# A change to a kernel

A Trainium2 kernel in raw Bass. Each change is traced through the code before it is run; then its result is given, and at the end why.

## The inputs

From the reference program:

~~~python
D_MODEL = 1024
BATCH = 1
SEQ = 256
DEPTH = 2
N_META = 16
DEEPNORM_ALPHA = (2 * DEPTH) ** 0.25
DEEPNORM_BETA = (8 * DEPTH) ** -0.25
LN_EPS = 1e-5
RG_WIDTH = 1344
RG_BLOCKS = 8
RG_BLOCK_W = RG_WIDTH // RG_BLOCKS
RG_CONV_W = 4
RG_C = 8.0
GLA_HEADS = 4
GLA_DK = D_MODEL // 2 // GLA_HEADS
GLA_DV = D_MODEL // GLA_HEADS
GLA_QK = GLA_HEADS * GLA_DK
GLA_VD = GLA_HEADS * GLA_DV
GLA_RANK = 16
GLA_TAU = 16.0
GLA_CHUNK = 64
GLA_PAD = (-N_META) % GLA_CHUNK
D_FF = 3584
N_EXPERTS = 8
TOP_K = 2
N_REC = (DEPTH + 1) // 2
N_GLA = DEPTH // 2
DEPTH_2 = 1
CHUNK = 64
Q_BLOCK = 128
EPS = 1e-6
MLA_HEADS = 8
MLA_NOPE = 64
MLA_ROPE = 32
MLA_QK = MLA_NOPE + MLA_ROPE
MLA_V = 64
MLA_Q_LORA = 384
MLA_KV_LORA = 256
ROPE_THETA = 10000.0
DIFF_HEADS = 4
DIFF_HEAD_DIM = 64
DIFF_V = 2 * DIFF_HEAD_DIM
REL_BUCKETS = 32
REL_MAX_DIST = 128
MIX_WIDTH = MLA_HEADS * MLA_V + DIFF_HEADS * DIFF_V
IN_WIDTH = sum(IN_WIDTHS)
IN_SPLITS = np.cumsum(IN_WIDTHS)[:-1].tolist()
N_GROUPS = 4
def setup_inputs(seed=0):
    out = dict(first_inputs(seed))
    for name, value in second_inputs(seed + 1).items():
        if name != "x":
            out[name + "_2"] = value
    return out
def setup_inputs(seed=0):
    import zlib
    import numpy as np
    out = dict(_drawn_inputs(seed))
    spreads = {}
    factors = {'rg_b_gates': 8.0,
     'gla_b_gate': 3.771,
     'gla_norm_g': 8.0,
     'b_ada_2': 2.726,
     'norm1_g_2': 6.603,
     'mla_cq_g_2': 8.0,
     'mla_ckv_g_2': 8.0,
     'mla_q_g_2': 8.0,
     'mla_k_g_2': 8.0,
     'diff_q_g_2': 8.0,
     'diff_k_g_2': 8.0,
     'lambda_q1_2': 8.0,
     'lambda_k1_2': 7.549,
     'lambda_q2_2': 8.0,
     'lambda_k2_2': 5.703,
     'diff_subln_g_2': 4.345,
     'norm2_g_2': 2.77,
     'b_rg_2': 7.099,
     'b_re_2': 8.0}
    for name, (base, spread) in spreads.items():
        noise = np.random.default_rng([zlib.crc32(name.encode()), seed]).standard_normal(out[name].shape)
        drawn = base * np.exp(spread * noise) if base else spread * noise
        out[name] = __import__('jax').numpy.asarray(drawn.astype(out[name].dtype))
    for name, factor in factors.items():
        out[name] = (out[name] * factor).astype(out[name].dtype)
    return out
~~~

## The kernel

This version passes the check below. Parts that the changes do not touch are left out, as marked.

~~~python
from contextlib import ExitStack
import math
import numpy as np
import concourse.bass as bass
from concourse import mybir
F32 = mybir.dt.float32
F32R = mybir.dt.float32r
I32 = mybir.dt.int32
U32 = mybir.dt.uint32
ALU = mybir.AluOpType
ACT = mybir.ActivationFunctionType
AX = mybir.AxisListType
ALPHA = (2 * 2) ** 0.25
LN_EPS = 1e-5
RMS_EPS = 1e-6
# ... lines 16 to 21 stand in the diff
         (8, 24), (12, 25), (16, 26), (23, 27), (32, 28), (46, 29), (64, 30), (91, 31)]
TILES = [(2, 16, 0), (0, 128, 16), (1, 128, 144)]
XTILES = [(0, 128, 16), (1, 128, 144)]
QTILES = [(0, 128, 0), (1, 128, 128)]
C_ID, C_CM, C_SM, C_AM, C_IF, C_UP, C_IO, C_END = 0, 128, 256, 528, 912, 928, 1056, 1312
# ... lines 27 to 40 left out
class Sig:
    counting = True
    def __init__(self, sem):
        self.s, self.n, self.value = sem, 0, {}
    def up(self, *keys, by=1):
        self.n += by
        for key in keys:
            self.value[key] = self.n
        return by
    def label(self, key):
        self.value[key] = self.n
    def at(self, *key):
        return 1 if Sig.counting else self.value[key]
class Banks:
    def __init__(self, ps):
        self.ps, self.of = ps, {}
        self.again()
    def again(self):
        self.turn, self.back = 0, [()] * 8
    def take(self, e, *key):
        while self.back[self.turn] is None:
            self.turn = (self.turn + 1) % 8
        i = self.turn
        self.turn = (i + 1) % 8
        for sig, *mark in self.back[i]:
            e.wait_ge(sig.s, sig.at(*mark))
        self.back[i] = None
        assert not Sig.counting or key not in self.of, key
        self.of[key] = i
        return self.ps[i]
    def give(self, key, *backs):
        self.back[self.of[key]] = backs
    def __call__(self, *key):
        return self.ps[self.of[key]]
class Count:
    def __getattr__(self, name):
        return self.step
    def step(self, *args, **more):
# ... lines 79 to 83 left out
class Stream:
    def __init__(self, raw, hi, lo, pe):
        self.raw, self.hi, self.lo, self.pe = raw, hi, lo, pe
        self.chunks, self.split, self.index, self.stop = [], [], {}, None
    def add(self, key, rows, n, pieces, split=True, zero=False):
        i = len(self.chunks)
        if split:
            self.split.append(i)
# ... lines 92 to 98 stand in the diff
    sem = lambda name: ctx.enter_context(nc.semaphore(name))
    sb = lambda name, shape, dt=F32: ctx.enter_context(nc.sbuf_tensor(name, shape, dt))
    pe, act, dve, pool = (Sig(sem(f"s_{n}_done")) for n in ("pe", "act", "dve", "pool"))
    bank = Banks([ctx.enter_context(nc.psum_tensor(f"ps{i}", [128, 512], F32)) for i in range(8)])
    landed = {n: Sig(sem(f"s_{n}_in")) for n in (
        "ident", "x", "vec", "row", "cst", "ln0", "ln1", "ln2", "ln3", "rw1", "rw2", "wgu", "bgr", "ngb", "pos0", "pos1",
# ... lines 105 to 112 stand in the diff
    st = sb("st", [128, 8, 2, 6])
    mv = sb("mv", [128, 3, 2])
    rs = sb("rs", [128, 2, 32])
# ... lines 116 to 119 left out
    gates = sb("gates", [128, 2, 16])
    masks = sb("masks", [128, 2, 16])
    gw = sb("gw", [128, 2, 64])
    gi = sb("gi", [128, 2, 8], U32)
    colA = sb("colA", [128, 128])
    colB = sb("colB", [128, 18])
# ... lines 126 to 134 stand in the diff
    def by_blocks(w, j, p):
        return lambda s: [(s.rearrange("p (i n) -> p i n", i=2), w[2 * p * j:2 * p * j + 2 * p, :].rearrange("(i p) n -> p i n", p=p))]
# ... lines 137 to 140 left out
        for _ in range(n):
            j = next(n_ada)
            M.add(("ada", j), 128, CW, by_rows(w_ada, 256 * j, 8, 256), split=False)
    def gate_pieces(j):
        def pieces(s):
            v = s.rearrange("p (g k n) -> p g k n", g=2, k=3)
            a, b = wgt[:, 2 * j].rearrange("g c n -> c g n"), wgt[:, 2 * j + 1].rearrange("g c n -> c g n")
            return [(v[0:112, :, 0, 0:168], a[0:112]), (v[0:56, :, 1, 0:168], a[112:168]),
                    (v[56:112, :, 1, 168:336], b[0:56]), (v[0:112, :, 2, 168:336], b[56:168])]
# ... lines 150 to 174 left out
    for nm, o in (("gv", 1024), ("gr", 2048)):
# ... lines 176 to 181 left out
    def moe_order(ne, F):
        if F > 512:
            return [(x, e_) for e_ in range(ne) for x in "ud"]
        return [("u", 0)] + [y for e_ in range(ne) for y in [("u", e_ + 1)] * (e_ + 1 < ne) + [("d", e_)]]
    def plan_moe(S, key, ne, F, f):
        for what, e_ in moe_order(ne, F):
# ... lines 188 to 196 left out
    f1 = lambda e_: (d["moe_w_in"][0, e_][:, 0:3584], d["moe_w_in"][0, e_][:, 3584:7168], d["moe_w_out"][0, e_])
    f2 = lambda e_: (d["w_gate_2"][0, e_], d["w_up_2"][0, e_], d["w_down_2"][0, e_])
# ... lines 199 to 206 left out
    for j in range(5, 8):
        M.add(("wi", j), 128, CW, by_rows(w_i2, 256 * j, 8, 256))
# ... lines 209 to 215 stand in the diff
            self.S = Stream([Sig(sem(f"s_{key}_raw{i}_in")) for i in range(NRAW)], Sig(sem(f"s_{key}_hi")),
                            Sig(sem(f"s_{key}_lo")), self.pe)
            plan_moe(self.S, key, ne, F, f)
            self.bank = Banks(bank.ps)
        def again(self):
            self.S.again()
# ... lines 222 to 232 stand in the diff
        phase_ctx[0].close()
        phase_ctx[0] = ExitStack()
        at[0] += 1
    def ph(name, shape, dt=F32):
        return phase_ctx[0].enter_context(nc.sbuf_tensor(f"{name}_{at[0]}", shape, dt))
    vT = ph("vT", [112, 12, 8])
    sp = ph("sp", [112, 6, 12])
# ... lines 240 to 244 left out
    I = ph("I", [112, 12, T])
# ... lines 246 to 270 left out
    def moe_tiles(F):
        return dict(hh=ph("hh", [128, 2, 1024], F32R), hl=ph("hl", [128, 2, 1024], F32R),
                    ah=ph("ah", [128, max(F // 128, 8), 128], F32R), al=ph("al", [128, max(F // 128, 8), 128], F32R),
                    sg=ph("sg", [128, 2, 512]), sel=ph("sel", [128, 2, 2, 128], F32R),
                    selT=ph("selT", [128, 4 if F == 512 else 3, 2, 128], F32R), gs=ph("gs", [128, 4]),
                    yh=ph("yh", [128, 1024], F32R), yl=ph("yl", [128, 1024], F32R),
                    y=ph("y", [128, 2, 1024]), rk=ph("rk", [128, 2, 16]), one=ph("one", [128, 128]), cnt=ph("cnt", [128, 2]))
    w1 = moe_tiles(3584)
# ... lines 279 to 288 left out
    hn = sb("hn", [128, 2, 1024])
# ... lines 290 to 306 left out
    rk16 = ph("rk16", [128, 2, 8])
# ... lines 308 to 316 stand in the diff
    def mm3(e, o, lh, ll, rh, rl, start, stop):
# ... lines 318 to 320 left out
    def weights(e, S, key):
        i = S.index[key]
        _, rows, n, _, s, _ = S.chunks[i]
        if s is None:
            e.wait_ge(S.raw[i % NRAW].s, S.raw[i % NRAW].at(i))
            return raw[0:rows, i % NRAW, 0:n]
        e.wait_ge(S.lo.s, S.lo.at(s))
        return whi[0:rows, s % NSPL, 0:n], wlo[0:rows, s % NSPL, 0:n]
    def used(S, key):
# ... lines 330 to 334 left out
        _, rows, n, _, _, _ = S.chunks[i]
# ... lines 336 to 343 left out
        _, rows, n, _, _, _ = S.chunks[i]
# ... lines 345 to 369 left out
    def act_turn(e, key, tiles, nk, hi, gain=None, shift=None, tmp=None):
# ... lines 371 to 390 left out
    def dve_turn(e, key, tiles, nk, hi, lo, gain=None, shift=None, tmp=None):
# ... lines 392 to 404 left out
                e.scalar_tensor_tensor(ol, p, gain(k), oh.bitcast(F32), ALU.mult, ALU.subtract).then_inc(dve.s, dve.up((key, "lo", k)))
            else:
                e.tensor_tensor(ol, x, oh.bitcast(F32), ALU.subtract).then_inc(dve.s, dve.up((key, "lo", k)))
# ... lines 408 to 413 left out
        for _ in range(3):
# ... lines 415 to 421 left out
        for key in keys:
# ... lines 423 to 464 left out
    def dve_ln(e, key, tiles, ready, s, n_split, sums=True):
# ... lines 466 to 474 left out
        for t, n, _ in tiles:
# ... lines 476 to 478 left out
        for t, n, _ in tiles:
# ... lines 480 to 485 left out
        for _ in range(n_split):
            split_lo(e, M, s)
            s += 1
        for t, n, _ in tiles:
# ... lines 490 to 497 left out
        sig = landed[f"ln{i}"]
# ... lines 499 to 504 left out
        for t, n, _ in tiles:
# ... lines 506 to 508 left out
        for t, n, _ in tiles:
# ... lines 510 to 527 left out
        sig = landed["vec"]
        for o, n, s in ((0, 4, d["rg_conv_w"][0]), (4, 1, d["rg_conv_b"]), (5, 2, d["rg_b_gates"][0]), (7, 1, d["rg_lambda"])):
            e.dma_start(vec[o:o + n, :], s).then_inc(sig.s, sig.up(("all",), by=16))
        sig = landed["row"]
# ... lines 532 to 607 left out
        e.tensor_scalar(sp[:, 5, :], sp[:, 5, :], 4.0, None, ALU.mult).then_inc(dve.s, dve.up(("sp",)))
# ... lines 609 to 705 left out
        for _ in range(2):
# ... lines 707 to 725 left out
        for _ in range(2):
# ... lines 727 to 771 left out
        for _ in range(2):
# ... lines 773 to 879 left out
    on = vt
# ... lines 881 to 900 left out
    def pe_chan(e, key, j, first=None):
# ... lines 902 to 909 left out
    def pe_tokm(e, key, j, tiles, n, tx=None):
# ... lines 911 to 919 left out
    def pe_rows_out(e, key, acc, tiles, tx, between=(None,) * 4):
# ... lines 921 to 949 left out
        for hh in range(4):
# ... lines 951 to 1015 left out
        for _ in range(2):
# ... lines 1017 to 1023 left out
        e.activation(fl(E1), fl(lg), ACT.Exp, scale=1.0 / 16).then_inc(act.s, act.up(("E1",)))
        e.activation(fl(E2), fl(lg), ACT.Exp, scale=-1.0 / 16).then_inc(act.s, act.up(("E2",)))
        e.activation(fl(E3), fl(bb), ACT.Exp, scale=1.0 / 16).then_inc(act.s, act.up(("E3",)))
        e.wait_ge(dve.s, dve.at("dec2"))
        e.activation(fl(E4), fl(lg), ACT.Exp, scale=1.0 / 16).then_inc(act.s, act.up(("E4",)))
# ... lines 1029 to 1035 left out
        for key, tiles, dst, f in (("gv", TILES, vt, ACT.Copy), ("gr", XTILES, rt, ACT.Silu)):
# ... lines 1037 to 1045 left out
        for _ in range(2):
# ... lines 1047 to 1053 left out
        for _ in range(2):
# ... lines 1055 to 1065 left out
        for _ in range(2):
# ... lines 1067 to 1071 left out
        for hh in range(4):
# ... lines 1073 to 1079 left out
        for hh in range(4):
            e.tensor_tensor_scan(bb[:, hh, :], cst[:, C_SM:C_SM + T], lg[:, hh, :], 0.0, ALU.mult, ALU.add).then_inc(dve.s, dve.up())
        e.wait_ge(dve.s, dve.n)
        for hh in range(4):
# ... lines 1084 to 1088 left out
        for hh in range(4):
# ... lines 1090 to 1131 left out
                        e.tensor_copy(o, a).then_inc(dve.s, dve.up(("S", ch, pr)))
# ... lines 1133 to 1156 left out
        for _ in range(2):
# ... lines 1158 to 1175 left out
    PARTS = [("h", 0), ("l", 0), ("h", 1), ("l", 1)]
    def pe_moe_ranks(e, C, w, ne):
        p = C.bank.take(e, "rank", ne)
        up = cst[:, C_UP:C_UP + 128]
        e.matmul(p[:, 0:ne], up, masks[:, 0, 0:ne], start=True, stop=True)
        e.matmul(p[:, 16:16 + ne], up, masks[:, 1, 0:ne], start=True, stop=False)
        e.matmul(p[:, 16:16 + ne], w["one"][:, :], masks[:, 0, 0:ne], start=False, stop=True)
# ... lines 1183 to 1195 stand in the diff
        Y = {(t, q): bk.take(e, key, "Y", t, q) for t in range(2) for q in range(2)}
        steps = gather_steps(F)
        def choose_sel(x):
            sel = w["sel"][:, x % 2]
            p = bk.take(e, key, "sel", x)
            e.wait_ge(C.dve.s, C.dve.at(key, "sel", x))
            for t in range(2):
                e.transpose(p[:, 128 * t:128 * t + 128], sel[:, t, :].bitcast(F32), idn)
            for t in range(2):
                ins = e.matmul(p[:, 256:257], sel[:, t, :].bitcast(F32), gates[:, t, x:x + 1], start=t == 0, stop=t == 1)
            ins.then_inc(C.pe.s, C.pe.up((key, "sel", x)))
            bk.give((key, "sel", x), (C.act, key, "gs", x))
        def part(x, i):
            hl, q = PARTS[i]
            src, sel = w["hh" if hl == "h" else "hl"], w["sel"][:, x % 2]
# ... lines 1211 to 1225 left out
        def turn(x, j):
            n = nj * x + j
            p = bk.take(e, key, "turn", x, j)
            e.wait_ge(C.dve.s, C.dve.at(key, "mul", x, j))
            for i in range(4):
                ins = e.transpose(p[:, 128 * i:128 * i + 128], w["sg"][:, n % 2, 128 * i:128 * i + 128], idn)
            ins.then_inc(C.pe.s, C.pe.up((key, "turn", x, j)))
            bk.give((key, "turn", x, j), (C.dve, key, "act", x, j))
        def scatter(x, t):
            if t == 0:
                e.wait_ge(C.dve.s, C.dve.at(key, "yl", x, 1))
            for q in range(2):
                for n in ("yh", "yl"):
                    ins = e.matmul(Y[t, q][:, :], w["selT"][:, x % ns, t, :], w[n][:, 512 * q:512 * q + 512],
                                   start=(x == 0 and n == "yh"), stop=(x == ne - 1 and n == "yl"))
            ins.then_inc(C.pe.s, C.pe.up((key, "scat", x, t)))
# ... lines 1242 to 1311 left out
    def act_moe(e, C, key, ne, F, w, s, extra=None):
        ne, nf, nj, nb, ns = moe_shape(ne, F)
        S, bk = C.S, C.bank
        steps = gather_steps(F)
        def choose_sel(x):
            p = bk(key, "sel", x)
            e.wait_ge(C.pe.s, C.pe.at(key, "sel", x))
            if x >= ns:
                e.wait_ge(C.pe.s, C.pe.at(key, "scat", x - ns, 1))
            e.activation(w["selT"][:, x % ns].rearrange("p t n -> p (t n)"), p[:, 0:256], ACT.Copy).then_inc(C.act.s, C.act.up())
            if x >= ns:
                e.wait_ge(C.dve.s, C.dve.at(key, "yl", x - ns, 1))
            e.activation(w["gs"][:, x % ns:x % ns + 1], p[:, 256:257], ACT.Copy).then_inc(C.act.s, C.act.up((key, "gs", x)))
        def part(x, i):
            hl, q = PARTS[i]
            if hl == "l" and nb == 2:
                return
            u = 128 * (x % 2)
            e.wait_ge(C.pe.s, C.pe.at(key, "part", x, i))
            e.activation((xh if hl == "h" else xl)[:, 4 * q:4 * q + 4, u:u + 128],
                         bk(key, "part", x, i)[:, :].rearrange("p (k n) -> p k n", k=4), ACT.Copy).then_inc(
                             C.act.s, C.act.up((key, "part", x, i)))
# ... lines 1334 to 1341 left out
        def turn(x, j):
            o = nf * (x % nb) + 4 * j
            e.wait_ge(C.pe.s, C.pe.at(key, "turn", x, j))
            if x >= nb:
                e.wait_ge(C.pe.s, C.pe.at(key, "D", x - nb))
            e.activation(w["ah"][:, o:o + 4, :].rearrange("p k n -> p (k n)"), bk(key, "turn", x, j)[:, :], ACT.Copy).then_inc(
                C.act.s, C.act.up((key, "ah", x, j)))
# ... lines 1349 to 1402 left out
    def dve_moe(e, C, key, ne, F, w, s, r=0, into=None, extra=None):
        ne, nf, nj, nb, ns = moe_shape(ne, F)
        S, bk = C.S, C.bank
        steps = gather_steps(F)
        def choose(x):
            if x >= ne:
                return
            if x >= 2:
                e.wait_ge(C.pe.s, C.pe.at(key, "part", x - 2, 3))
            for t in range(2):
                e.tensor_scalar(w["sel"][:, x % 2, t, :], cst[:, C_IO + 128 * r:C_IO + 128 * r + 128], w["rk"][:, t, x:x + 1],
                                masks[:, t, x:x + 1], ALU.is_equal, ALU.mult).then_inc(C.dve.s, C.dve.up((key, "sel", x)))
        def part(x, i):
            hl, q = PARTS[i]
            if hl == "h" or nb == 1:
                return
            u = 128 * (x % 2)
            e.wait_ge(C.pe.s, C.pe.at(key, "part", x, i))
            e.tensor_copy(xl[:, 4 * q:4 * q + 4, u:u + 128], bk(key, "part", x, i)[:, :].rearrange("p (k n) -> p k n", k=4)).then_inc(
                C.dve.s, C.dve.up((key, "part", x, i)))
# ... lines 1423 to 1428 left out
        def turn(x, j):
            o = nf * (x % nb) + 4 * j
            e.wait_ge(C.act.s, C.act.at(key, "ah", x, j))
            oh, ol = (w[n][:, o:o + 4, :].rearrange("p k n -> p (k n)") for n in ("ah", "al"))
            e.tensor_tensor(ol, bk(key, "turn", x, j)[:, :], oh.bitcast(F32), ALU.subtract).then_inc(C.dve.s, C.dve.up((key, "act", x, j)))
# ... lines 1434 to 1461 left out
                        e.scalar_tensor_tensor(w["yl"][:, o], bk(key, "D", x, q)[:, :], gs, w["yh"][:, o].bitcast(F32),
                                               ALU.mult, ALU.subtract).then_inc(C.dve.s, C.dve.up((key, "yl", x, q)))
# ... lines 1464 to 1499 left out
    def wait_every(e, C, mark):
        for sig in (C.pe, C.act, C.dve):
            e.wait_ge(sig.s, sig.at(mark))
    def moe_again(e, C, key, ne, F, w, flag, engine, into=None):
        wait_every(e, main, "round_" + key)
        e.wait_ge(pool.s, pool.at("round_" + key))
        with e.If(e.value_load(flag[0:1, 0:1], min_val=0, max_val=1) != 0):
# ... lines 1507 to 1516 left out
            elif engine == "dve":
                for s in range(NSPL):
                    split_lo(e, C.S, s)
# ... lines 1520 to 1534 stand in the diff
        for t, _, cc in QTILES:
            for k in range(8):
                if t == 0:
                    e.wait_ge(dve.s, dve.at(tx, "lo", k))
                ins = mm3(e, p[:, 32 * t:32 * t + n], xh[:, k, cc:cc + 128], xl[:, k, cc:cc + 128], rwh[:, k, 0:n], rwl[:, k, 0:n],
                          k == 0, k == 7)
        ins.then_inc(pe.s, pe.up((key, "logits")))
        bank.give((key, "logits"), (dve, key, "logits"))
    logits = lambda key, n: bank(key, "logits")[:, 0:64].rearrange("p (t n) -> p t n", t=2)[:, :, 0:n]
# ... lines 1544 to 1561 left out
    def dve_top2_gates(e, key, n):
# ... lines 1563 to 1569 left out
        e.tensor_tensor(masks[:, :, 0:n], masks[:, :, 0:n], gw[:, :, 16:16 + n], ALU.add).then_inc(dve.s, dve.up((key, "masks")))
# ... lines 1571 to 1574 left out
        e.tensor_tensor(gates[:, :, 0:n], gates[:, :, 0:n], gw[:, :, 0:n], ALU.add).then_inc(dve.s, dve.up((key, "gates")))
    bcast = lambda nm: d[nm].partition_broadcast(128)
    def pe_route1(e):
        pe_router(e, "m1", 8, "rw1", "x4")
        e.wait_ge(dve.s, dve.at("m1", "one"))
        e.wait_ge(dve.s, dve.at("m1", "masks"))
        pe_moe_ranks(e, main, w1, 8)
        e.wait_ge(dve.s, dve.at("m1", "gates"))
        e.wait_ge(dve.s, dve.at("m1", "hl"))
# ... lines 1584 to 1601 stand in the diff
            e.wait_ge(s.s, s.at("end_gla"))
        for t in range(2):
            sig = landed[f"pos{t}"]
            e.dma_start(pi[:, t:t + 1], d["positions_2"][0, 128 * t:128 * t + 128].rearrange("(p a) -> p a", a=1)).then_inc(
                sig.s, sig.up(("all",), by=16))
        e.dma_start(pkb, bcast("positions_2")).then_inc(landed["posr"].s, landed["posr"].up(("all",), by=16))
# ... lines 1608 to 1612 left out
        for nm in ("pos0", "pos1", "posr", "relb"):
            e.wait_ge(landed[nm].s, landed[nm].at("all"))
        e.tensor_copy(pf[:, :], pi[:, :]).then_inc(dve.s, dve.up(("pf",)))
        for dst, src in ((i2, pkb), (j2, pi)):
# ... lines 1617 to 1629 left out
        for i, (_, bk) in enumerate(STEPS):
# ... lines 1631 to 1633 left out
    def pool_rel(e):
        e.wait_ge(landed["relb"].s, landed["relb"].at("all"))
        e.wait_ge(dve.s, dve.at("dl"))
        for hh in range(4):
            e.wait_ge(pool.s, pool.n)
            e.tensor_scalar(bias[:, hh, :], cst[:, C_AM:C_AM + 384], rb[:, 60 + hh:61 + hh], None, ALU.add).then_inc(pool.s, pool.up())
            for i, (th, _) in enumerate(STEPS):
                e.wait_ge(pool.s, pool.n)
                e.tensor_scalar(stp[:, :], rel[:, :], float(th), dl[:, i, hh:hh + 1], ALU.is_ge, ALU.mult).then_inc(pool.s, pool.up())
                e.wait_ge(pool.s, pool.n)
# ... lines 1644 to 1649 stand in the diff
    vv = pj[:, :, 0:512]
    k4 = [kk[:, t, :].rearrange("p (h n) -> p h n", n=96) for t in range(2)]
# ... lines 1652 to 1672 left out
    def pool_mid(e):
        pool_ln(e, 3, (dve, "dl"))
        sig = landed["small"]
# ... lines 1676 to 1690 left out
        e.tensor_scalar(hn[:, 1, :], h[:, 1, :], rs[:, 1, 1:2], None, ALU.mult).then_inc(dve.s, dve.up((key, "hn")))
    def act_tokm(e, key, j, tiles, s, dst, f=ACT.Copy):
        for t, n, _ in tiles:
# ... lines 1694 to 1776 left out
        bk = [bank.take(e, "values", B, t) for t in range(2)]
# ... lines 1778 to 1855 left out
        for t, _, cc in QTILES:
# ... lines 1857 to 2056 left out
    def dve_mid(e):
# ... lines 2058 to 2155 left out
                e.tensor_tensor(pj[:, t, a], bank("wo", t, q)[:, :], g1t[:, a], ALU.mult).then_inc(dve.s, dve.up(("gated", t, q)))
# ... lines 2157 to 2161 left out
        for t in range(2):
            e.wait_ge(dve.s, dve.n)
            e.tensor_tensor(hn[:, t, :], hn[:, t, :], gain2, ALU.mult).then_inc(dve.s, dve.up())
            e.wait_ge(dve.s, dve.n)
            e.tensor_tensor(hn[:, t, :], hn[:, t, :], shift2, ALU.add).then_inc(dve.s, dve.up())
# ... lines 2167 to 2172 stand in the diff
        for s in (pe, act, dve):
            e.wait_ge(s.s, s.at("end_mid"))
        sig = landed["br"]
        e.dma_start(br[:, 0:4], bcast("b_rg_2")).then_inc(sig.s, sig.up(by=16))
        e.dma_start(br[:, 4:20], bcast("b_re_2")).then_inc(sig.s, sig.up(("all",), by=16))
        pool.label(("round_m2",))
    def pe_route2(e):
        pe_router(e, "m2", 20, "rw2", "x7")
        e.wait_ge(dve.s, dve.at("m2", "one"))
        e.wait_ge(dve.s, dve.at("m2", "masks"))
        pe_moe_ranks(e, main, w2, 16)
        e.wait_ge(dve.s, dve.at("m2", "gates"))
        e.wait_ge(dve.s, dve.at("m2", "hl"))
# ... lines 2186 to 2192 stand in the diff
                act.s, act.up(("group",)))
        act_top2(e, "m2")
    def dve_route2(e):
        e.wait_ge(pe.s, pe.at("end_mid"))
# ... lines 2197 to 2203 stand in the diff
            dve.s, dve.up(("m2", "logits")))
# ... lines 2205 to 2215 left out
        for t in range(2):
            e.tensor_scalar(gm[:, t, :].rearrange("p (g n) -> p g n", n=4), groups, tw[:, t, 8:9], None, ALU.is_equal).then_inc(
# ... lines 2218 to 2225 left out
        dve_top2(e, "m2", 20, 16)
# ... lines 2227 to 2242 stand in the diff
            e.wait_ge(dve.s, dve.n)
            e.tensor_tensor(y2[:, t, :], y2[:, t, :], g2t[:, :], ALU.mult).then_inc(dve.s, dve.up())
            e.wait_ge(dve.s, dve.n)
            e.tensor_tensor(h[:, t, :], h[:, t, :], y2[:, t, :], ALU.add).then_inc(dve.s, dve.up(("result", t)))
    def sp_out(e):
        sig = landed["out"]
        for t in range(2):
            e.wait_ge(dve.s, dve.at("result", t))
            e.dma_start(out[0, 128 * t:128 * t + 128, :], h[:, t, :]).then_inc(sig.s, sig.up(("all",), by=16))
        e.wait_ge(sig.s, sig.at("all"))
    def sp_program(e):
        sp_setup(e)
# ... lines 2255 to 2261 stand in the diff
        pe_rg(e)
# ... lines 2263 to 2265 left out
        pe_moe(e, main, "m1", 8, 3584, w1)
        pe.label(("round_m1",))
# ... lines 2268 to 2276 stand in the diff
        s = act_rg(e)
# ... lines 2278 to 2280 left out
        act_moe(e, main, "m1", 8, 3584, w1, s)
# ... lines 2282 to 2292 stand in the diff
        s = dve_rg(e)
# ... lines 2294 to 2296 left out
        dve_moe(e, main, "m1", 8, 3584, w1, s, 0, h, dve_rel)
# ... lines 2298 to 2308 stand in the diff
        pool_ffn_before(e)
# ... lines 2310 to 2312 left out
        pool_rel(e)
# ... lines 2314 to 2320 stand in the diff
        program_(count)
    Sig.counting = False
    for sig in (pe, act, dve, pool, *landed.values()):
# ... lines 2324 to 2329 stand in the diff
        block = ctx.enter_context(nc.Block())
# ... lines 2331 to 2369 left out
~~~

## The check

Each version is built for the chip and then run in the instruction-level simulator with its race detector on. The run must end, and the outputs must be finite and agree with the reference within bounds. A version can fail by a data race, a semaphore race, a deadlock, NaN or inf, wrong values, a read of memory that it has not written, or a refusal by the build. The simulator fills memory that was never written with NaN and refuses most reads of bytes that still belong to an earlier tile. The race detector takes semaphore waits and drains, with what follows from them, as order. Queue order serves between TensorE's matmuls and transposes, except in the row-tile case below; on another engine it does not order a compute instruction's write after an earlier compute instruction's read, whatever the distance. It also counts as data races, when nothing orders them, two engines on one PSUM bank and 32-partition quadrant, reads included; two matmuls from different row tiles of one tiling mode into one bank and quadrant; and two Pool instructions in which different Q7 cores both read or both write the same 16 partitions, the cores being counted from each operand's start partition. A wait on an engine's compute instruction covers its earlier compute instructions. Most reads of SBUF or PSUM bytes last written under another tensor's name are refused, padding included.

## Change 1, to the kernel above

~~~diff
--- before.py
+++ after.py
@@ -16,6 +16,7 @@
 T = 272
 CW = 2048
 NRAW, NSPL = 4, 3
+NRING, CAP = 13, 64
 LAMBDA_INIT = 0.8 - 0.6 * math.exp(-0.3 * 0)
 STEPS = [(-90, 14), (-63, 13), (-45, 12), (-31, 11), (-22, 10), (-15, 9), (-11, 8), (-7, 7), (-6, 6), (-5, 5),
          (-4, 4), (-3, 3), (-2, 2), (-1, 1), (0, 0), (1, 17), (2, 18), (3, 19), (4, 20), (5, 21), (6, 22), (7, 23),
@@ -92,7 +93,7 @@
         self.index[key] = i
         self.chunks.append((key, rows, n, pieces, len(self.split) - 1 if split else None, zero))
     def again(self):
-        for sig in (*self.raw, self.hi, self.lo):
+        for sig in (*self.raw, *((self.hi, self.lo) if self.hi is not None else ())):
             sig.n = 0
 def build(nc, d, out):
     ctx = ExitStack()
@@ -105,8 +106,17 @@
         "posr", "relb", "small", "br", "out")}
     M = Stream([Sig(sem(f"s_raw{i}_in")) for i in range(NRAW)], Sig(sem("s_hi")), Sig(sem("s_lo")), pe)
     cst = sb("cst", [128, C_END])
-    xh = sb("xh", [128, 8, T], F32R)
-    xl = sb("xl", [128, 8, T], F32R)
+    with ExitStack() as own:
+        right = lambda name, shape, dt=F32: own.enter_context(nc.sbuf_tensor(name, shape, dt, side="right"))
+        xh = right("xh", [128, 8, T], F32R)
+        xl = right("xl", [128, 8, T], F32R)
+        raw = right("raw", [128, NRAW, CW])
+        whi = right("whi", [128, NSPL, CW], F32R)
+        wlo = right("wlo", [128, NSPL, CW], F32R)
+    right = lambda name, shape, dt=F32: ctx.enter_context(nc.sbuf_tensor(name, shape, dt, side="right"))
+    xg = right("xg", [128, 8, T])
+    xslot = right("xslot", [128, 8 * T])
+    ring = right("ring", [128, NRAW + 2 * NSPL, CW])
     h = sb("h", [128, 3, 1024])
     lnt = sb("lnt", [128, 2048])
     lng, lnb = lnt[:, 0:1024], lnt[:, 1024:2048]
@@ -126,9 +136,6 @@
     modc = sb("modc", [128, 48])
     row1 = sb("row1", [1, 512])
     flags = sb("flags", [128, 2], I32)
-    raw = sb("raw", [128, NRAW, CW], F32)
-    whi = sb("whi", [128, NSPL, CW], F32R)
-    wlo = sb("wlo", [128, NSPL, CW], F32R)
     idn = cst[:, C_ID:C_ID + 128]
     def by_rows(w, o, m, n):
         return lambda s: [(s.rearrange("p (k n) -> p k n", k=m), w[:, o:o + n].rearrange("(k p) n -> p k n", p=128))]
@@ -209,7 +216,15 @@
     M.add(("wi", 8), 128, 8 * 160, by_rows(w_i2, 2048, 8, 160))
     for j in range(4):
         M.add(("wo", j), 128, CW, by_blocks(d["w_o_2"][0], j, 128))
-    plan_moe(M, "m2", 16, 512, f2)
+    def plan_pairs(S, key):
+        rows_of = lambda w, j, m: (lambda s: [(s.rearrange("p (k n) -> p k n", k=m), w.rearrange("(p k) n -> p k n", p=128)[:, j * m:j * m + m, :])])
+        for what, x in moe_order(8, 512):
+            for nm, n in (("g", "w_gate_2"), ("u", "w_up_2")) if what == "u" else (("d", "w_down_2"),):
+                for j in range(2):
+                    for u in range(2):
+                        S.add((key, x, nm, j, u), 128, CW, rows_of(d[n][0, 2 * x + u], j, 2 if nm == "d" else 4), split=False)
+    R2 = Stream([Sig(sem(f"s_ring{i}_in")) for i in range(NRING)], None, None, pe)
+    plan_pairs(R2, "m2")
     class Again:
         def __init__(self, key, ne, F, f):
             self.pe, self.act, self.dve = (Sig(sem(f"s_{key}_{n}_done")) for n in ("pe", "act", "dve"))
@@ -222,11 +237,21 @@
             self.bank.again()
             for sig in (self.pe, self.act, self.dve):
                 sig.n = 0
+    class Again2(Again):
+        def __init__(self, keys):
+            self.pe, self.act, self.dve = (Sig(sem(f"s_m2_{n}_done")) for n in ("pe", "act", "dve"))
+            self.S = Stream([Sig(sem(f"s_m2_ring{i}_in")) for i in range(NRING)], None, None, self.pe)
+            for key in keys:
+                plan_pairs(self.S, key)
+            self.bank = Banks(bank.ps)
     class Main:
         pass
     main = Main()
     main.pe, main.act, main.dve, main.S, main.bank = pe, act, dve, M, bank
-    again1, again2 = Again("m1", 8, 3584, f1), Again("m2", 16, 512, f2)
+    second = Main()
+    second.pe, second.act, second.dve, second.S, second.bank = pe, act, dve, R2, bank
+    ROUNDS2 = ("m2b", "m2c", "m2d")
+    again1, again2 = Again("m1", 8, 3584, f1), Again2(ROUNDS2)
     at = [0]
     phase_ctx = [ExitStack()]
     def phase():
@@ -308,9 +333,13 @@
     pe2 = ph("pe2", [128, 2])
     ssum = ph("ssum", [128, 4, 2, 2, 4])
     phase()
-    w2 = moe_tiles(512)
+    w2 = dict(hh=ph("hh", [128, 2, 8, 128], F32R), hl=ph("hl", [128, 2, 8, 128], F32R), ah=ph("ah", [128, 2, 4, 128]),
+              sg=ph("sg", [128, 2, 512]), sel=ph("sel", [128, 2, 2, 128], F32R), selT=ph("selT", [128, 3, 2, 128], F32R),
+              gs=ph("gs", [128, 3]), yh=ph("yh", [128, 1024], F32R), yl=ph("yl", [128, 1024], F32R), y=ph("y", [128, 2, 1024]),
+              rk=ph("rk", [128, 2, 16]), one=ph("one", [128, 128]), cnt=ph("cnt", [128, 2]))
+    more = ph("more", [128, 2, CW])
     br = ph("br", [128, 20])
-    g2t = ph("g2t", [128, 1024])
+    g2t = lnt[:, 0:1024]
     big = ph("big", [128, 2, 24])
     gm = ph("gm", [128, 2, 16], I32)
     phase_ctx[0].close()
@@ -1183,13 +1212,13 @@
         e.matmul(p[:, 32:32 + ne], w["one"][:, :], masks[:, 0, 0:ne], start=True, stop=False)
         e.matmul(p[:, 32:32 + ne], w["one"][:, :], masks[:, 1, 0:ne], start=False, stop=True).then_inc(C.pe.s, C.pe.up(("rank", ne)))
         C.bank.give(("rank", ne), (dve, "flag", ne))
-    def dve_moe_ranks(e, w, ne, flag):
+    def dve_moe_ranks(e, w, ne, flag, cap):
         p = bank("rank", ne)
         e.wait_ge(pe.s, pe.at("rank", ne))
         e.tensor_copy(w["rk"][:, :, 0:ne], p[:, 0:32].rearrange("p (t n) -> p t n", t=2)[:, :, 0:ne]).then_inc(dve.s, dve.up())
         e.tensor_reduce(w["cnt"][:, 0:1], p[:, 32:32 + ne], AX.X, ALU.max).then_inc(dve.s, dve.up())
         e.wait_ge(dve.s, dve.n)
-        e.tensor_scalar(flag, w["cnt"][:, 0:1], 128.0, None, ALU.is_gt).then_inc(dve.s, dve.up(("flag", ne)))
+        e.tensor_scalar(flag, w["cnt"][:, 0:1], float(cap), None, ALU.is_gt).then_inc(dve.s, dve.up(("flag", ne)))
     def pe_moe(e, C, key, ne, F, w, extra=None):
         ne, nf, nj, nb, ns = moe_shape(ne, F)
         S, bk = C.S, C.bank
@@ -1520,15 +1549,14 @@
                 dve_moe(e, C, key, ne, F, w, NSPL, 1, into)
                 C.dve.label(("end",))
             wait_every(e, C, "end")
-    def act_moe_parts(e, key, w, src):
-        for t in range(2):
-            e.activation(w["hh"][:, t, :], src[:, t, :], ACT.Copy).then_inc(act.s, act.up((key, "hh", t)))
-    def dve_moe_parts(e, key, w, src):
-        e.memset(w["one"][:, :], 1.0).then_inc(dve.s, dve.up((key, "one")))
+    def act_moe_parts(e, key, hh, src):
+        for t in range(2):
+            e.activation(hh(t), src(t), ACT.Copy).then_inc(act.s, act.up((key, "hh", t)))
+    def dve_moe_parts(e, key, one, hh, hl, src):
+        e.memset(one[:, :], 1.0).then_inc(dve.s, dve.up((key, "one")))
         for t in range(2):
             e.wait_ge(act.s, act.at(key, "hh", t))
-            e.tensor_tensor(w["hl"][:, t, :], src[:, t, :], w["hh"][:, t, :].bitcast(F32), ALU.subtract).then_inc(
-                dve.s, dve.up((key, "hl")))
+            e.tensor_tensor(hl(t), src(t), hh(t).bitcast(F32), ALU.subtract).then_inc(dve.s, dve.up((key, "hl")))
     def pe_router(e, key, n, split, tx):
         p = bank.take(e, key, "logits")
         e.wait_ge(dve.s, dve.at(split))
@@ -1584,18 +1612,18 @@
     def act_route1(e):
         e.wait_ge(pe.s, pe.at("end_gla"))
         e.wait_ge(dve.s, dve.at("end_gla"))
-        act_moe_parts(e, "m1", w1, h)
+        act_moe_parts(e, "m1", lambda t: w1["hh"][:, t, :], lambda t: h[:, t, :])
         act_top2(e, "m1")
     def dve_route1(e):
         e.wait_ge(pe.s, pe.at("end_gla"))
         e.wait_ge(act.s, act.at("end_gla"))
         e.wait_ge(dve.s, dve.n)
-        dve_moe_parts(e, "m1", w1, h)
+        dve_moe_parts(e, "m1", w1["one"], lambda t: w1["hh"][:, t, :], lambda t: w1["hl"][:, t, :], lambda t: h[:, t, :])
         e.wait_ge(pe.s, pe.at("m1", "logits"))
         e.tensor_copy(gw[:, :, 0:8], logits("m1", 8)).then_inc(dve.s, dve.up(("m1", "logits")))
         dve_top2(e, "m1", 0, 8)
         dve_top2_gates(e, "m1", 8)
-        dve_moe_ranks(e, w1, 8, flags[:, 0:1])
+        dve_moe_ranks(e, w1, 8, flags[:, 0:1], 128)
         e.wait_ge(dve.s, dve.n)
     def pool_route1(e):
         for s in (pe, act, dve):
@@ -1644,6 +1672,246 @@
                 e.tensor_tensor(bias[:, hh, :], bias[:, hh, :], stp[:, :], ALU.add).then_inc(pool.s, pool.up())
         pool.label(("bias",))
         pool.label(("round_m1",))
+    last_lo = [(M.lo, M.chunks[M.index["wo", i]][4]) for i in range(4)]
+    last_use = [(pe, "used", M.index["wo", i]) for i in range(4)]
+    raw_of = lambda i: ring[:, M.index["wo", i] % NRAW, :]
+    hi_of = lambda i: ring[:, NRAW + M.chunks[M.index["wo", i]][4] % NSPL, :]
+    lo_of = lambda i: ring[:, NRAW + NSPL + M.chunks[M.index["wo", i]][4] % NSPL, :]
+    SLOTS = ([(raw_of(i), (last_lo[i],)) for i in range(4)] + [(f(i), (last_use[i],)) for i in (1, 2, 3) for f in (hi_of, lo_of)]
+             + [(more[:, i, :], ((pe, "end_mid"), (act, "end_mid"), (dve, "end_mid"))) for i in range(2)]
+             + [(xslot[:, 0:CW], ((pe, "m2", "logits"),))])
+    def load_ring(e, C):
+        for i, (_, _, _, pieces, _, _) in enumerate(C.S.chunks):
+            slot, before = SLOTS[i % NRING]
+            if i >= NRING:
+                e.wait_ge(C.pe.s, C.pe.at("ring", i - NRING))
+            elif C is second:
+                for sig, *mark in before:
+                    e.wait_ge(sig.s, sig.at(*mark))
+            for dst, src in pieces(slot):
+                e.dma_start(dst, src).then_inc(C.S.raw[i % NRING].s, C.S.raw[i % NRING].up((i,), by=16))
+    def pair_weights(e, C, key, x, nm, j, m):
+        both = []
+        for u in range(2):
+            i = C.S.index[key, x, nm, j, u]
+            e.wait_ge(C.S.raw[i % NRING].s, C.S.raw[i % NRING].at(i))
+            both.append(SLOTS[i % NRING][0].rearrange("p (k n) -> p k n", k=m))
+        return both
+    def pair_used(C, key, x, nm, j):
+        return [("ring", C.S.index[key, x, nm, j, u]) for u in range(2)]
+    NP = 8
+    def pe_pairs(e, C, key, w, extra=None):
+        bk = C.bank
+        Y = {(t, q): bk.take(e, key, "Y", t, q) for t in range(2) for q in range(2)}
+        def choose_sel(x):
+            sel = w["sel"][:, x % 2]
+            p = bk.take(e, key, "sel", x)
+            e.wait_ge(C.dve.s, C.dve.at(key, "sel", x))
+            for t in range(2):
+                e.transpose(p[:, 128 * t:128 * t + 128], sel[:, t, :].bitcast(F32), idn)
+            for t in range(2):
+                for u in range(2):
+                    ins = e.matmul(p[64 * u:64 * u + 64, 256:257], sel[:, t, 64 * u:64 * u + 64].bitcast(F32),
+                                   gates[:, t, 2 * x + u:2 * x + u + 1], start=t == 0, stop=t == 1)
+            ins.then_inc(C.pe.s, C.pe.up((key, "sel", x)))
+            bk.give((key, "sel", x), (C.act, key, "gs", x))
+        def part(x, q):
+            sel = w["sel"][:, x % 2]
+            p = bk.take(e, key, "part", x, q)
+            for k in range(4):
+                for t in range(2):
+                    e.matmul(p[:, 128 * k:128 * k + 128], w["hh"][:, t, 4 * q + k, :], sel[:, t, :], start=t == 0, stop=False)
+                    ins = e.matmul(p[:, 128 * k:128 * k + 128], w["hl"][:, t, 4 * q + k, :], sel[:, t, :], start=False, stop=t == 1)
+            ins.then_inc(C.pe.s, C.pe.up((key, "part", x, q)))
+            bk.give((key, "part", x, q), (C.act, key, "part", x, q))
+        def turn(x):
+            p = bk.take(e, key, "turn", x)
+            e.wait_ge(C.dve.s, C.dve.at(key, "mul", x))
+            for i in range(4):
+                ins = e.transpose(p[:, 128 * i:128 * i + 128], w["sg"][:, x % 2, :].rearrange("p (j i) -> p i j", i=4)[:, i, :], idn)
+            ins.then_inc(C.pe.s, C.pe.up((key, "turn", x)))
+            bk.give((key, "turn", x), (C.act, key, "ah", x))
+        def scatter(x):
+            e.wait_ge(C.dve.s, C.dve.at(key, "yl", x, 1))
+            for t in range(2):
+                for q in range(2):
+                    for n in ("yh", "yl"):
+                        ins = e.matmul(Y[t, q][:, :], w["selT"][:, x % 3, t, :], w[n][:, 512 * q:512 * q + 512],
+                                       start=(x == 0 and n == "yh"), stop=(x == NP - 1 and n == "yl"))
+            ins.then_inc(C.pe.s, C.pe.up((key, "scat", x)))
+        def up(x, before):
+            e.wait_ge(C.act.s, C.act.at(key, "part", x, 1))
+            u = 128 * (x % 2)
+            step = 0
+            for nm in "gu":
+                p = bk.take(e, key, nm, x)
+                for kh in range(2):
+                    both = pair_weights(e, C, key, x, nm, kh, 4)
+                    for k in range(4):
+                        kk_ = 4 * kh + k
+                        for v in range(2):
+                            ins = e.matmul(p[64 * v:64 * v + 64, :], xg[:, kk_, u + 64 * v:u + 64 * v + 64], both[v][:, k, :],
+                                           start=kk_ == 0, stop=kk_ == 7)
+                    ins.then_inc(C.pe.s, C.pe.up(*pair_used(C, key, x, nm, kh), (key, nm, x)))
+                    step += 1
+                    if step == 1 and x + 1 < NP:
+                        choose_sel(x + 1)
+                    if step == 2 and before >= 0:
+                        scatter(before)
+                    if step in (2, 3) and x + 1 < NP:
+                        part(x + 1, step - 2)
+                    if extra is not None:
+                        extra(e, x, step)
+                bk.give((key, nm, x), (C.act, key, "silu", x) if nm == "g" else (C.dve, key, "mul", x))
+        def down(x):
+            D = [bk.take(e, key, "D", x, q) for q in range(2)]
+            for j in range(2):
+                if j == 0:
+                    e.wait_ge(C.act.s, C.act.at(key, "ah", x))
+                both = pair_weights(e, C, key, x, "d", j, 2)
+                for i in range(2):
+                    f = 2 * j + i
+                    for q in range(2):
+                        for v in range(2):
+                            ins = e.matmul(D[q][64 * v:64 * v + 64, :], w["ah"][:, x % 2, f, 64 * v:64 * v + 64],
+                                           both[v][:, i, 512 * q:512 * q + 512], start=f == 0, stop=f == 3)
+                ins.then_inc(C.pe.s, C.pe.up(*pair_used(C, key, x, "d", j), (key, "D", x)))
+                if j == 0 and x + 1 < NP:
+                    turn(x + 1)
+            for q in range(2):
+                bk.give((key, "D", x, q), (C.dve, key, "yl", x, q))
+        choose_sel(0)
+        part(0, 0)
+        part(0, 1)
+        up(0, -1)
+        turn(0)
+        for x in range(NP):
+            if x + 1 < NP:
+                up(x + 1, x - 1)
+            else:
+                scatter(x - 1)
+            down(x)
+        scatter(NP - 1)
+        for t, q in Y:
+            bk.give((key, "Y", t, q), (C.dve, key, "out"))
+    def act_pairs(e, C, key, w, extra=None):
+        bk = C.bank
+        def choose_sel(x):
+            p = bk(key, "sel", x)
+            e.wait_ge(C.pe.s, C.pe.at(key, "sel", x))
+            if x >= 3:
+                e.wait_ge(C.pe.s, C.pe.at(key, "scat", x - 3))
+                e.wait_ge(C.dve.s, C.dve.at(key, "yl", x - 3, 1))
+            e.activation(w["selT"][:, x % 3].rearrange("p t n -> p (t n)"), p[:, 0:256], ACT.Copy).then_inc(C.act.s, C.act.up())
+            e.activation(w["gs"][:, x % 3:x % 3 + 1], p[:, 256:257], ACT.Copy).then_inc(C.act.s, C.act.up((key, "gs", x)))
+        def part(x, q):
+            u = 128 * (x % 2)
+            e.wait_ge(C.pe.s, C.pe.at(key, "part", x, q))
+            e.activation(xg[:, 4 * q:4 * q + 4, u:u + 128], bk(key, "part", x, q)[:, :].rearrange("p (k n) -> p k n", k=4),
+                         ACT.Copy).then_inc(C.act.s, C.act.up((key, "part", x, q)))
+        def turn(x):
+            e.wait_ge(C.pe.s, C.pe.at(key, "turn", x))
+            if x >= 2:
+                e.wait_ge(C.pe.s, C.pe.at(key, "D", x - 2))
+            e.activation(w["ah"][:, x % 2].rearrange("p k n -> p (k n)"), bk(key, "turn", x)[:, :], ACT.Copy).then_inc(
+                C.act.s, C.act.up((key, "ah", x)))
+        def up(x):
+            for step in range(1, 5):
+                if step == 1 and x + 1 < NP:
+                    choose_sel(x + 1)
+                if step == 2:
+                    e.wait_ge(C.pe.s, C.pe.at(key, "g", x))
+                    if x >= 2:
+                        e.wait_ge(C.pe.s, C.pe.at(key, "turn", x - 2))
+                    e.activation(w["sg"][:, x % 2, :], bk(key, "g", x)[:, :], ACT.Silu).then_inc(C.act.s, C.act.up((key, "silu", x)))
+                if step in (2, 3) and x + 1 < NP:
+                    part(x + 1, step - 2)
+                if extra is not None:
+                    extra(e, x, step)
+        def down(x):
+            if x + 1 < NP:
+                turn(x + 1)
+            e.wait_ge(C.pe.s, C.pe.at(key, "D", x))
+            if x:
+                e.wait_ge(C.pe.s, C.pe.at(key, "scat", x - 1))
+            e.wait_ge(C.act.s, C.act.at(key, "gs", x))
+            for q in range(2):
+                e.activation(w["yh"][:, 512 * q:512 * q + 512], bk(key, "D", x, q)[:, :], ACT.Copy,
+                             scale=w["gs"][:, x % 3:x % 3 + 1]).then_inc(C.act.s, C.act.up((key, "yh", x, q)))
+        choose_sel(0)
+        part(0, 0)
+        part(0, 1)
+        up(0)
+        turn(0)
+        for x in range(NP):
+            if x + 1 < NP:
+                up(x + 1)
+            down(x)
+    def dve_pairs(e, C, key, w, r, extra=None):
+        bk = C.bank
+        def choose(x):
+            if x >= NP:
+                return
+            if x >= 2:
+                e.wait_ge(C.pe.s, C.pe.at(key, "part", x - 2, 1))
+            for t in range(2):
+                for u in range(2):
+                    e.tensor_scalar(w["sel"][:, x % 2, t, 64 * u:64 * u + 64], cst[:, C_IO + CAP * r:C_IO + CAP * r + CAP],
+                                    w["rk"][:, t, 2 * x + u:2 * x + u + 1], masks[:, t, 2 * x + u:2 * x + u + 1],
+                                    ALU.is_equal, ALU.mult).then_inc(C.dve.s, C.dve.up((key, "sel", x)))
+        def up(x):
+            for step in range(1, 5):
+                if step == 4:
+                    g = w["sg"][:, x % 2, :]
+                    e.wait_ge(C.act.s, C.act.at(key, "silu", x))
+                    e.wait_ge(C.pe.s, C.pe.at(key, "u", x))
+                    e.tensor_tensor(g, g, bk(key, "u", x)[:, :], ALU.mult).then_inc(C.dve.s, C.dve.up((key, "mul", x)))
+                if extra is not None:
+                    extra(e, x, step)
+            choose(x + 2)
+        def down(x):
+            for q in range(2):
+                o = slice(512 * q, 512 * q + 512)
+                e.wait_ge(C.act.s, C.act.at(key, "yh", x, q))
+                e.scalar_tensor_tensor(w["yl"][:, o], bk(key, "D", x, q)[:, :], w["gs"][:, x % 3:x % 3 + 1],
+                                       w["yh"][:, o].bitcast(F32), ALU.mult, ALU.subtract).then_inc(C.dve.s, C.dve.up((key, "yl", x, q)))
+        choose(0)
+        choose(1)
+        up(0)
+        for x in range(NP):
+            if x + 1 < NP:
+                up(x + 1)
+            down(x)
+        e.wait_ge(C.pe.s, C.pe.at(key, "scat", NP - 1))
+        for t in range(2):
+            for q in range(2):
+                o = w["y"][:, t, 512 * q:512 * q + 512]
+                p = bk(key, "Y", t, q)[:, :]
+                if r == 0:
+                    ins = e.tensor_copy(o, p)
+                else:
+                    ins = e.tensor_tensor(o, o, p, ALU.add)
+                ins.then_inc(C.dve.s, C.dve.up((key, "out")))
+    def pairs_again(e, engine):
+        C = again2
+        wait_every(e, main, "round_m2")
+        e.wait_ge(pool.s, pool.at("round_m2"))
+        with e.If(e.value_load(flags[0:1, 1:2], min_val=0, max_val=1) != 0):
+            if engine == "sp":
+                load_ring(e, C)
+            for r, key in enumerate(ROUNDS2):
+                if engine == "pe":
+                    pe_pairs(e, C, key, w2)
+                    C.pe.label(("end",))
+                elif engine == "act":
+                    act_pairs(e, C, key, w2)
+                    C.act.label(("end",))
+                elif engine == "dve":
+                    if r:
+                        e.wait_ge(C.dve.s, C.dve.n)
+                    dve_pairs(e, C, key, w2, r + 1)
+                    C.dve.label(("end",))
+            wait_every(e, C, "end")
     tmpT = sq.rearrange("p (a n) -> p a n", a=2)
     src_n = lambda t, k: hn[:, t, 128 * k:128 * k + 128]
     nlam = l2[:, 2:3]
@@ -2167,6 +2435,8 @@
         dve.label(("end_mid",))
         return s
     y2 = w2["y"]
+    hh2, hl2 = (lambda t: w2["hh"][:, t]), (lambda t: w2["hl"][:, t])
+    hn_cols = lambda t: hn[:, t, :].rearrange("p (j k) -> p k j", k=8)
     dg2 = [y2[:, 0, 512 * q:512 * q + 512].rearrange("p (a n) -> p a n", a=4) for q in range(2)]
     groups = cst[:, C_IO:C_IO + 4].unsqueeze(2).to_broadcast([128, 4, 4])
     def pool_route2(e):
@@ -2186,7 +2456,7 @@
     def act_route2(e):
         e.wait_ge(pe.s, pe.at("end_mid"))
         e.wait_ge(dve.s, dve.at("end_mid"))
-        act_moe_parts(e, "m2", w2, hn)
+        act_moe_parts(e, "m2", hh2, hn_cols)
         e.wait_ge(dve.s, dve.at("group"))
         for t in range(2):
             e.activation(tw[:, t, 10:14], gw[:, t, 0:4], ACT.Exp, bias=tw[:, t, 9:10], accum_out=tw[:, t, 14:15]).then_inc(
@@ -2197,7 +2467,7 @@
         e.wait_ge(act.s, act.at("end_mid"))
         e.wait_ge(dve.s, dve.n)
         e.memset(big[:, :, :], -3.0e38).then_inc(dve.s, dve.up())
-        dve_moe_parts(e, "m2", w2, hn)
+        dve_moe_parts(e, "m2", w2["one"], hh2, hl2, hn_cols)
         e.wait_ge(pe.s, pe.at("m2", "logits"))
         e.wait_ge(landed["br"].s, landed["br"].at("all"))
         e.tensor_tensor(gw[:, :, 0:20], logits("m2", 20), br[:, :].unsqueeze(1).to_broadcast([128, 2, 20]), ALU.add).then_inc(
@@ -2227,16 +2497,16 @@
         e.wait_ge(dve.s, dve.n)
         e.tensor_tensor(tw[:, :, 4:5], tw[:, :, 4:5], tw[:, :, 15:16], ALU.mult).then_inc(dve.s, dve.up())
         dve_top2_gates(e, "m2", 16)
-        dve_moe_ranks(e, w2, 16, flags[:, 1:2])
+        dve_moe_ranks(e, w2, 16, flags[:, 1:2], CAP)
         e.wait_ge(dve.s, dve.n)
     def pe_last_gate(e, x, step):
-        if (x, step) == (3, 4):
+        if (x, step) == (2, 4):
             pe_spread(e, "g2", w2["one"], dg2)
     def act_last_gate(e, x, step):
-        if (x, step) == (3, 4):
+        if (x, step) == (2, 4):
             act_spread(e, "g2", g2t)
     def dve_last_gate(e, x, step):
-        if (x, step) == (3, 4):
+        if (x, step) == (2, 4):
             dve_spread(e, "g2", modc[:, 40:48], dg2)
     def dve_out(e):
         for t in range(2):
@@ -2255,7 +2525,8 @@
         load_chunks(e, M, 0, first)
         moe_again(e, again1, "m1", 8, 3584, w1, flags[:, 0:1], "sp")
         load_chunks(e, M, first, len(M.chunks))
-        moe_again(e, again2, "m2", 16, 512, w2, flags[:, 1:2], "sp")
+        load_ring(e, second)
+        pairs_again(e, "sp")
         sp_out(e)
     def pe_program(e):
         pe_setup(e)
@@ -2268,9 +2539,9 @@
         moe_again(e, again1, "m1", 8, 3584, w1, flags[:, 0:1], "pe")
         pe_mid(e)
         pe_route2(e)
-        pe_moe(e, main, "m2", 16, 512, w2, pe_last_gate)
+        pe_pairs(e, second, "m2", w2, pe_last_gate)
         pe.label(("round_m2",))
-        moe_again(e, again2, "m2", 16, 512, w2, flags[:, 1:2], "pe")
+        pairs_again(e, "pe")
     def act_program(e):
         M.stop = first_split
         act_setup(e)
@@ -2282,11 +2553,11 @@
         act.label(("round_m1",))
         moe_again(e, again1, "m1", 8, 3584, w1, flags[:, 0:1], "act")
         M.stop = len(M.split)
-        s = act_mid(e)
+        act_mid(e)
         act_route2(e)
-        act_moe(e, main, "m2", 16, 512, w2, s, act_last_gate)
+        act_pairs(e, second, "m2", w2, act_last_gate)
         act.label(("round_m2",))
-        moe_again(e, again2, "m2", 16, 512, w2, flags[:, 1:2], "act")
+        pairs_again(e, "act")
     def dve_program(e):
         M.stop = first_split
         dve_setup(e)
@@ -2298,11 +2569,11 @@
         dve.label(("round_m1",))
         moe_again(e, again1, "m1", 8, 3584, w1, flags[:, 0:1], "dve", h)
         M.stop = len(M.split)
-        s = dve_mid(e)
+        dve_mid(e)
         dve_route2(e)
-        dve_moe(e, main, "m2", 16, 512, w2, s, 0, None, dve_last_gate)
+        dve_pairs(e, second, "m2", w2, 0, dve_last_gate)
         dve.label(("round_m2",))
-        moe_again(e, again2, "m2", 16, 512, w2, flags[:, 1:2], "dve")
+        pairs_again(e, "dve")
         dve_out(e)
     def pool_program(e):
         pool_setup(e)
@@ -2314,7 +2585,7 @@
         moe_again(e, again1, "m1", 8, 3584, w1, flags[:, 0:1], "pool")
         pool_mid(e)
         pool_route2(e)
-        moe_again(e, again2, "m2", 16, 512, w2, flags[:, 1:2], "pool")
+        pairs_again(e, "pool")
     Sig.counting = True
     count = Count()
     for program_ in (pe_program, act_program, dve_program, pool_program, sp_program):
@@ -2324,6 +2595,7 @@
         sig.n = 0
     bank.again()
     M.again()
+    R2.again()
     again1.again()
     again2.again()
     with ctx:
~~~

### Trace

1. Hunks in order.
- Constants: `NRING, CAP = 13, 64`. `Stream.again` tolerates `hi is None`.
- SBUF: `xh`, `xl`, `raw`, `whi`, `wlo` are taken on the right side and released. `xg`, `xslot`, `ring` are then taken over the same span.
- Plan: `plan_pairs`, stream `R2`, `Again2`, `second`, three extra rounds.
- Phase tiles: new `w2`, `more`; `g2t` becomes `lnt[:, 0:1024]`.
- `dve_moe_ranks` takes `cap`; the parts helpers take lambdas.
- New loader and pair loops: `SLOTS`, `load_ring`, `pe_pairs`, `act_pairs`, `dve_pairs`, `pairs_again`.
- Route 2 uses `hn_cols`; the last gate moves to (2, 4); the programs call the pair forms.

2. Space. Old `w2` with `g2t` is about 54 KiB. The new one is 8+8+4+4+2+3+4+4+8 = 45 KiB of main tiles plus 16 for `more`, about 61. The `w1` phase has 14 KiB each for `ah` and `al` and totals about 69, so it stays the larger. The right-side span is 8704 + 8704 + 10·8192 bytes under either set of names.

3. Do the aliased names meet? Reads go under the name that wrote. `xg` is written by `act_pairs` and read by `pe_pairs`; ring slots are written by DMA and read through `SLOTS`. Columns 256 to 271 of `xg` are never read. `xg` lies on `xh` and `xslot` on `xl`, because sizes and order agree. For `ring`, index 0 must be `raw[0]`, 4 `whi[0]`, 7 `wlo[0]`, as `raw_of`, `hi_of`, `lo_of` assume. That holds if successive right-side tensors ascend. If they are stacked downward, `ring[0]` would be `wlo[0]`, guarded only by `last_lo`, and a DMA could race PE. The printed lines do not settle the direction; this stays an open risk.

4. Ring waits under the assumed layout. A raw slot waits for the lo split of its `wo` chunk, the last reader of raw. The hi/lo slots use i = 1, 2, 3, whose split indices are consecutive and so distinct mod 3, and wait for PE's `used`. The slots in `more` wait for three `end_mid` marks. `xslot` waits for `(pe, "m2", "logits")`, after the router's last read of `xl`. Whether Pool still touches the phase bytes of `more` is in lines left out.

5. Chunk order. `moe_order(8, 512)` gives u0, u1, d0, u2, d1 and so on to d7. An up step is 8 chunks and a down step 4, 96 in all. PE runs `up(0)`, then `up(x + 1)`, `down(x)`: the same order. Chunk 13 waits for `("ring", 0)`, set by the first g half of pair 0. Thirteen slots always hold the needed two, so there is no cycle. Chunks 0 and 13 share a semaphore, but 13 is issued only after PE has waited for 16 and used chunk 0, so different DMAs cannot meet one wait.

6. Layout of values. `hn_cols` gives hh[p, t, k, j] = hn[p, t, 8j+k], so `part` leaves model index 8j+k on partition j, block k. The weights use `(p k) n`, row 8p+k: they agree. `turn` reads column 4j+i and puts f = 4j+i on partition j; `w_down` row 4p+k agrees, with `f = 2 * j + i`. Halves of 64 slots carry experts 2x and 2x+1 in `sel`, `gs`, `xg`, `ah` and D alike.

7. PSUM flags. The g/u and D matmuls write partitions 0–63 and 64–127 of one bank, interleaved. The PSUM page of the Trainium skill clears bits per bank and quadrant, so the halves do not disturb each other. In `choose_sel` the start matmuls clear bits, not the finished transposed data. In `part` each k finishes at t = 1 before the next starts. All use 128 rows, so no row tiles differ. M = 64 at column 0 or 64 is legal. The fp32 stationary and moving operands match in type.

8. Banks. Y holds four. In `up`, g or u holds one while `sel` and `part` give back at once. In `down`, D holds two and `turn` takes one of the other two. Its bank's last tenant waits for `gs`, `mul`, `spread` or `silu`, all served before on ACT and DVE. At (2, 4) `pe_spread` has u held and three others to rotate through; how many it takes is left out.

9. Cross-engine order, middle trip, `up(4)` with before = 2. ACT's `choose_sel(5)` waits for scat 2 and yl 2. PE issues scat 2 at step 2, after its own sel 5, and needs only yl 2, which `down(2)` on DVE gives after yh 2, which needs scat 1 from `up(3)`. No circle.

10. Reuse. `sel[x % 2]` is rewritten after part (x−2, 1), its last reader. `sg` waits for turn x−2, `ah` for D x−2. `yh` waits for scat x−1, which itself waited for `yl`, so both ACT's write and DVE's earlier read are ordered. `yl` is covered by the following yh wait. `xg`'s half x%2 is overwritten after PE's part x, queued behind up x−2. `gs` is read by ACT after its own wait.

11. Last trip: `scatter(6)`, `down(7)`, `scatter(7)`. Does `yh` for x = 7 wait for scat 6? Yes, and PE issues that scatter before `down(7)`. DVE waits for scat 7 before reading Y.

12. Extra rounds. `C_IO + CAP * r` with r to 3 ends at 256 = the iota's width, so ranks 0 to 255 are all covered. DVE waits on `C.dve.n` between rounds, so y's read-modify-write is ordered. ACT's first `selT[0]` write waits for PE's new sel 0, which follows scat 7 of the old round. The first round is fenced by `wait_every(e, main, "round_m2")`. Bank keys differ by round name.

13. Last gate: DVE builds `dg2` in `y2` after mul 2, PE reads it at the same trip, and y is overwritten only after scat 7. `lnt` is idle after `end_mid`. All three engines moved to (2, 4) together. `act_mid` and `dve_mid` now meet `M.stop` without m2 chunks; their split calls are left out.

14. Weighing. Reuse, bank order, slot counts, indices and ranges close on printed lines. The riskiest new access is the ring DMA over `raw`, `whi` and `wlo` while the last `wo` chunks run; `SLOTS` closes it with `last_lo` and `last_use`, provided the right-side order is as the indices assume. If not, a data race would come first. No printed line shows a fault, so the forecast is a pass with that reservation.

Verdict before the run: it passes the check (chance of passing: 66 in 100).

### Result

The version failed with a data race.

~~~text
RaceCondition: Single-core race (core 0)
WRITE(ring) without proper synchronization with prior op READ(wlo) which is PE instruction #9132, but this WRITE is only synchronized with PE instructions through #9106. The current op is SDMA packets on HWDGE queue of SP (qSPDynamicHW) engines 0,1,2,3,4,5,6,7,8,9,10,11,12,13,14,15 (#473 on engine 0).
Prior Instruction I-18166 :  PE Matmult out=[dt.float32@ps3_set:[[512, 128], [1, 256]]] in=[dt.float32r@wlo_set+2048:[[6144, 128], [1, 256]], dt.float32r@xh_set+128:[[2176, 128], [1, 128]]] start_tensor_calc=False stop_tensor_calc=False tile_size=(128, 128) tile_position=(0, 0) 
Current Instruction I-1671 :  SP DMACopy wait:S[s_lo]>=430 out=[dt.float32@ring_set+2048:[[20480, 128], [1, 2048]]] in=[dt.float32@in_w_gate_2_set:[[4096, 128], [1, 2048]]] queue=qSPDynamicHW mode=Copy oob_is_err=True cce_op=AluOpType.bypass single_packet=False ant_dge_precooked=True  update:S[s_ring0_in]+=16
~~~

## Trying a fix

Step 3 named this as its open risk. The write at `ring`+2048 is slot 1, picked by `raw_of`, and waits only for `s_lo`>=430. It lies on `wlo`+2048, slot 1, which PE #9132 reads. All three index helpers need the descending layout.

~~~diff
--- before.py
+++ after.py
@@ -1675,7 +1675,7 @@
     last_lo = [(M.lo, M.chunks[M.index["wo", i]][4]) for i in range(4)]
     last_use = [(pe, "used", M.index["wo", i]) for i in range(4)]
-    raw_of = lambda i: ring[:, M.index["wo", i] % NRAW, :]
-    hi_of = lambda i: ring[:, NRAW + M.chunks[M.index["wo", i]][4] % NSPL, :]
-    lo_of = lambda i: ring[:, NRAW + NSPL + M.chunks[M.index["wo", i]][4] % NSPL, :]
+    raw_of = lambda i: ring[:, 2 * NSPL + M.index["wo", i] % NRAW, :]
+    hi_of = lambda i: ring[:, NSPL + M.chunks[M.index["wo", i]][4] % NSPL, :]
+    lo_of = lambda i: ring[:, M.chunks[M.index["wo", i]][4] % NSPL, :]
     SLOTS = ([(raw_of(i), (last_lo[i],)) for i in range(4)] + [(f(i), (last_use[i],)) for i in (1, 2, 3) for f in (hi_of, lo_of)]
              + [(more[:, i, :], ((pe, "end_mid"), (act, "end_mid"), (dve, "end_mid"))) for i in range(2)]
~~~

Slots 0 to 2 now lie on `wlo`, 3 to 5 on `whi` and 6 to 9 on `raw`, so `last_lo` guards bytes that only the splits read and `last_use` guards PE's operands. The ten indices stay distinct and space is unchanged. What remains is what the early stop hid: Pool's use of the bytes under `more`, and the pair loops, which have not yet run to the end. A pass is likely. Chance of passing: 80 in 100.

The patched version passed the check.

The pass confirms the downward order and cures the fault: each wait now guards the bytes it names. It adds no order and gives up none of the change. The patched version was not run on a chip. The forecast's "bytes that only the splits read" is too wide: `weights` also hands PE `raw[0:rows, i % NRAW, 0:n]` for unsplit chunks. Slots 0 to 2 lay on `wlo` before the patch too; only the helpers moved.

## Why change 1 failed

A wait makes an overwrite safe only if it covers the earlier accesses to the bytes overwritten: `last_lo` ends the reads of a raw buffer, not PE's reads of `wlo`. Before the change the m2 chunks went through `M` into the same three buffers, with that stream's own waits. A chip could be harmed: the code has no wait between this DMA and the matmul, so gate weights could replace pending `wlo` weights.

The trace in hindsight. Step 3 reached the fault and left it open, claiming that the printed lines do not settle the direction. They give strong evidence: `xh` is allocated first with `side="right"`, before the later sizes are given, so it would naturally take the right end and the next tensor must lie below it.

Step 4 went on "under the assumed layout". Step 14 kept the reservation but still forecast a pass, and its claim that no printed line shows a fault overlooks the same allocation order.

Step 3's remark that `xg` lies on `xh` and `xslot` on `xl` fits either direction; only the order inside `ring` was at stake. In the failing version `hi_of` and `lo_of` were misplaced too: `ring[4..9]` are `whi[1]`, `whi[2]` and all of `raw`, so raw buffers got `last_use` marks of `wo` chunks chosen for other slots. That run stopped at its first race and does not show whether those accesses also race; the patched version moved all three helpers at once, so its pass does not tell either.

To carry over. When one new tensor replaces several released ones allocated with `side="right"`, lay out the offsets from the right end downward and check that each slot's wait covers the last accesses to the bytes actually under it, by naming the last reader or something ordered after it.
